# A change to a kernel

A Trainium2 kernel in Tile. Each change is traced through the code before it is run; then its result is given, and at the end why.

## The inputs

From the reference program:

~~~python
D_MODEL = 1024
BATCH = 1
SEQ = 1024
DEPTH = 1
DEC_BATCH = 8
DEC_SEQ = 16
PAST_LEN = 512
CHUNK = 64
BAND_CHUNKS = 8
WINDOW = BAND_CHUNKS * CHUNK
ATT_HEADS = 16
ATT_HEAD_DIM = 64
ATT_WIDTH = ATT_HEADS * ATT_HEAD_DIM
MAX_REL = 256
SSD_WIDTH = 2 * D_MODEL
SSD_HEAD_DIM = 64
SSD_HEADS = SSD_WIDTH // SSD_HEAD_DIM
SSD_GROUPS = 4
SSD_STATE = 128
CONV_WIDTH = 4
CONV_CH = SSD_WIDTH + 2 * SSD_GROUPS * SSD_STATE
N_BRANCH = 2
EPS = 1e-6
IN_SIZES = (ATT_WIDTH, ATT_WIDTH, ATT_WIDTH, ATT_WIDTH, SSD_WIDTH, CONV_CH, SSD_HEADS, N_BRANCH * D_MODEL)
IN_DIM = sum(IN_SIZES)
IN_SPLITS = tuple(int(v) for v in np.cumsum(IN_SIZES)[:-1])
kernel_name = "hybrid_chunkband_ssd_streaming_step"
_drawn_inputs = setup_inputs
def setup_inputs(seed: int = 0) -> dict:
    key = jax.random.key(seed)
    ks = jax.random.split(key, 32)
    f32 = jnp.float32
    rows = min(WINDOW, PAST_LEN)
    nrm = lambda k, shp, sc: jax.random.normal(k, shp, f32) * sc
    dt0 = jnp.exp(jax.random.uniform(ks[20], (DEPTH, SSD_HEADS), f32, np.log(1e-3), np.log(1e-1)))
    return {
        "x_prompt": nrm(ks[0], (BATCH, SEQ, D_MODEL), 1.0),
        "x_sample": nrm(ks[1], (DEC_BATCH, DEC_SEQ, D_MODEL), 1.0),
        "c_prompt": nrm(ks[2], (BATCH, D_MODEL), 1.0),
        "c_sample": nrm(ks[3], (DEC_BATCH, D_MODEL), 1.0),
        "cache_k": nrm(ks[4], (DEPTH, DEC_BATCH, rows, ATT_HEADS, ATT_HEAD_DIM), 1.0),
        "cache_v": nrm(ks[5], (DEPTH, DEC_BATCH, rows, ATT_HEADS, ATT_HEAD_DIM), 1.0),
        "state_conv": nrm(ks[6], (DEPTH, DEC_BATCH, CONV_WIDTH - 1, CONV_CH), 1.0),
        "state_ssm": nrm(ks[7], (DEPTH, DEC_BATCH, SSD_HEADS, SSD_HEAD_DIM, SSD_STATE), 0.5),
        "norm_g": 1.0 + nrm(ks[8], (DEPTH, D_MODEL), 0.02),
        "w_ada": nrm(ks[9], (DEPTH, D_MODEL, 3 * D_MODEL), 0.5 * D_MODEL ** -0.5),
        "b_ada": nrm(ks[10], (DEPTH, 3 * D_MODEL), 0.01),
        "w_in": nrm(ks[11], (DEPTH, D_MODEL, IN_DIM), D_MODEL ** -0.5),
        "q_norm_g": 1.0 + nrm(ks[12], (DEPTH, ATT_HEAD_DIM), 0.02),
        "k_norm_g": 1.0 + nrm(ks[13], (DEPTH, ATT_HEAD_DIM), 0.02),
        "rel_bias": nrm(ks[14], (DEPTH, ATT_HEADS, 2 * MAX_REL + 1), 0.1),
        "w_att_proj": nrm(ks[15], (DEPTH, ATT_WIDTH, D_MODEL), ATT_WIDTH ** -0.5),
        "conv_w": nrm(ks[16], (DEPTH, CONV_WIDTH, CONV_CH), CONV_WIDTH ** -0.5),
        "conv_b": nrm(ks[17], (DEPTH, CONV_CH), 0.01),
        "dt_bias": dt0 + jnp.log(-jnp.expm1(-dt0)),
        "a_log": jnp.log(jax.random.uniform(ks[18], (DEPTH, SSD_HEADS), f32, 1.0, 16.0)),
        "d_skip": 1.0 + nrm(ks[19], (DEPTH, SSD_HEADS), 0.1),
        "ssd_norm_g": 1.0 + nrm(ks[21], (DEPTH, SSD_WIDTH), 0.02),
        "w_ssd_proj": nrm(ks[22], (DEPTH, SSD_WIDTH, D_MODEL), SSD_WIDTH ** -0.5),
        "w_out": nrm(ks[23], (DEPTH, D_MODEL, D_MODEL), D_MODEL ** -0.5),
    }
def setup_inputs(seed=0):
    import zlib
    import numpy as np
    out = dict(_drawn_inputs(seed))
    spreads = {}
    factors = {'cache_k': 8.0,
     'cache_v': 7.56,
     'q_norm_g': 8.0,
     'k_norm_g': 2.81,
     'rel_bias': 8.0,
     'conv_b': 3.789,
     'd_skip': 4.985,
     'ssd_norm_g': 8.0}
    for name, (base, spread) in spreads.items():
        noise = np.random.default_rng([zlib.crc32(name.encode()), seed]).standard_normal(out[name].shape)
        drawn = base * np.exp(spread * noise) if base else spread * noise
        out[name] = __import__('jax').numpy.asarray(drawn.astype(out[name].dtype))
    for name, factor in factors.items():
        out[name] = (out[name] * factor).astype(out[name].dtype)
    return out
~~~

## The kernel

This version passes the check below. Parts that the changes do not touch are left out, as marked.

~~~python
from contextlib import ExitStack
import concourse.bass as bass
import concourse.tile as tile
from concourse import mybir
from concourse._compat import with_exitstack
F32 = mybir.dt.float32
F32R = mybir.dt.float32r
F16 = mybir.dt.float16
BF16 = mybir.dt.bfloat16
U16 = mybir.dt.uint16
I32 = mybir.dt.int32
AF = mybir.ActivationFunctionType
ALU = mybir.AluOpType
P = 128
D = 1024
KT = D // P
NP = 1024
NB = 8
NS = 16
NT = NP + NB * NS
G3 = NT // 3
NH = 16
HD = 64
NU = NH // 2
# ... lines 25 to 27 left out
NCV = 24
HALO = 3
# ... lines 30 to 57 left out
class Arena:
# ... lines 59 to 66 left out
    def set_layout(self, start, spec):
        slots = {}
        at = start
        for tag, n, size in spec:
            slots[tag] = []
            for _ in range(n):
                slots[tag].append((at, size))
                at += size
        assert at <= self.cols, at
        return slots
    def alloc(self, slots, tag, cols, cold=None):
        best = None
        for at, size in slots[tag]:
            assert cols <= size, (tag, cols, size)
            if any(a < at + size and at < a + s for a, s in self.live.items()):
# ... lines 82 to 92 left out
        if best is None:
            raise NoSlot(f"{tag}: {sorted(self.live.items())}")
# ... lines 95 to 104 left out
    def __init__(self, arena, at, cols, half=False):
        self.arena, self.at, self.cols = arena, at, cols
# ... lines 107 to 115 left out
class Order:
# ... lines 117 to 122 left out
    def __init__(self, tc, instructions, pinned, cuts, slow, fill):
        self.tc, self.slow, self.fill = tc, slow, fill
# ... lines 125 to 160 left out
    def cost(self, x):
        e, op = self.engine(x), x.opcode
        outs = [a for a in x.outs if hasattr(a, "bass_ap")]
        ins = [a for a in x.ins if hasattr(a, "bass_ap")]
        p, n, dt = self.shape(outs[0])
        m = max([n] + [self.shape(a)[1] for a in ins[:1]])
        if e == "PE":
            rows, cols = x.tile_size
            moving = self.shape(ins[0])
# ... lines 170 to 179 left out
        if e == "DVE":
# ... lines 181 to 184 left out
            elif op == "TensorScalarPtr" and len([a for a in ins if self.shape(a)[1] > 1]) < 2:
# ... lines 186 to 196 left out
    def build(self):
        units, self.of, last = [], {}, None
        for x in self.list:
            e = self.engine(x)
            if e == "PE":
# ... lines 202 to 204 left out
                if last and last["key"] == key and x.name not in self.cuts and (small or len(last["ins"]) < 3):
                    last["ins"].append(x)
                    self.of[x.name] = last
                    continue
            u = {"eng": e, "ins": [x], "i": len(units), "pred": {}, "succ": [], "key": None}
# ... lines 210 to 217 left out
        for x in self.list:
# ... lines 219 to 223 left out
            acc = [(a, False) for a in x.ins if hasattr(a, "bass_ap")] + [(a, True) for a in x.outs if hasattr(a, "bass_ap")]
# ... lines 225 to 249 left out
        for u in units:
            costs = [self.cost(x) for x in u["ins"]]
            u["busy"] = sum(c for c, _ in costs)
            u["at"] = u["i"] + self.FILL * (u["ins"][0].name in self.fill)
            u["lat"] = u["busy"] - costs[-1][0] + costs[-1][1]
            u["dma"] = u["ins"][0].opcode == "DMACopy" or u["ins"][0].opcode.startswith("DmaTranspose")
        self.tiles = tiles
        opener, members = {}, {}
        for name, (tag, us) in tiles.items():
# ... lines 259 to 268 left out
        for name, (tag, us) in members.items():
            if any(x.name in self.cuts for x in units[us[0]]["ins"]) and tag == "g":
                for j in us[1:]:
                    if units[j]["eng"] == "PE":
                        for k, kind in units[j]["pred"].items():
# ... lines 274 to 278 left out
    def run(self):
# ... lines 280 to 285 left out
        slots = {t: [0.0] * n for t, n in self.SLOTS.items()}
# ... lines 287 to 292 left out
        def add(u):
            r = safe = 0.0
            for j, kind in u["pred"].items():
                v = units[j]
                if v["eng"] == u["eng"] and not v["dma"]:
                    t = finish[j] if kind == 2 and u["eng"] != "PE" else start[j]
                    m = 0.0
                else:
                    t = finish[j] + 60
                    m = self.SAFE_DMA if v["dma"] else self.SAFE[u["eng"]]
                r = max(r, t)
                safe = max(safe, t + m)
            u["r"], u["safe"] = r, safe
            ready[u["eng"]].append(u)
# ... lines 307 to 310 left out
        while n < len(units):
# ... lines 312 to 328 left out
            assert best, ("no unit can go on", [(e, [(u["i"], u["ins"][0].name) for u in ready[e]][:4]) for e in engines])
# ... lines 330 to 372 left out
    def apply(self):
        info = mybir.DependencyInfo(mybir.DependencyClass.NoSync, mybir.DependencyReason.DATA)
        for us in self.order.values():
            xs = [x for u in us for x in u["ins"]]
# ... lines 377 to 379 left out
def trunk_kernel(ctx: ExitStack, tc: tile.TileContext, h, again):
    nc = tc.nc
    sb = ctx.enter_context(tc.tile_pool(name="sb", bufs=1))
    psd = ctx.enter_context(tc.tile_pool(name="psd", bufs=3, space=bass.MemoryType.PSUM))
    psg = ctx.enter_context(tc.tile_pool(name="psg", bufs=3, space=bass.MemoryType.PSUM))
    pss = ctx.enter_context(tc.tile_pool(name="pss", bufs=1, space=bass.MemoryType.PSUM))
    drp = ctx.enter_context(tc.tile_pool(name="drp", bufs=1, space=bass.MemoryType.DRAM))
    base = sb.tile([P, HCOLS], F32, name="arena")
    arena = Arena(base, HCOLS)
# ... lines 389 to 428 left out
    NSUM = 2
    NSLOT = 12
# ... lines 431 to 434 left out
    Z0 = Q0 + 4 * 512
    E0 = Z0 + 2 * 1024 + 5 * NT + (NSLOT + 2) * 640 + 4 * 512 + 4 * 256 + 3 * 128 + 3 * 84
    E0 = (E0 + 31) // 32 * 32
    XW = 3 * 288 + 2 * 256
    L_RAW = arena.set_layout(fixed[0], [("raw", 3, 1024)])
    L_H = arena.set_layout(H0, [("h", 16, HN)])
    L_W = arena.set_layout(W0, [("w", 4, 512)])
    L_W3 = arena.set_layout(V0, [("w", 2, 4 * NQL)])
    L_Q = arena.set_layout(Q0, [("q", 4, 512)])
    L_ATT = arena.set_layout(Z0, [("Q", 1, 16 * P), ("T", 5, NT), ("S", NSLOT, 640), ("U", 2, 640), ("K", 4, 512), ("q", 2, 256), ("d", 2, 256),
                                  ("k", 2, 128), ("p", 1, 128), ("n", 2, 36 + 3 * 16), ("t", 6, 14)])
    L_ATT["Z"] = L_ATT["T"][2:]
    L_SSD = arena.set_layout(Z0, [("X", 1, XW), ("R", 2, 1184), ("t", 8, 36), ("pad", 1, 576), ("T", 9, NT), ("Y", 1, 1184), ("H", 1, 1024),
                                  ("g", 3, G3)])
    L_SSD["T"] = L_SSD["T"] + arena.set_layout(V0, [("T", 4, NT)])["T"]
    L_SUM = arena.set_layout(E0 - NSUM * 1024, [("s", NSUM, 1024)])
    L_HEAD = dict(L_SSD, T=[x for x in L_SSD["T"] if x[0] + x[1] <= Z0 + 7 * NT])
    L_TAIL = arena.set_layout(Z0, [("T", 17, NT)])
    assert Z0 + 17 * NT + 2 * 384 <= E0
    L_WD = arena.set_layout(W0, [("w", 7, 1024)])
    L_HH = arena.set_layout(H0, [("T", 8, NT)])
    L_WQ = arena.set_layout(W0, [("w", (Z0 - W0) // 512, 512)])
    L_SM = arena.set_layout(Z0 + 17 * NT, [("e", 2, 384)])
    L_START = arena.set_layout(Z0, [("T", 11, NT), ("ada", 5, 1024), ("e", 2, 256)])
    L_START["ada"] = L_START["ada"] + arena.set_layout(E0, [("ada", 8, 1024)])["ada"]
    L_MORE = arena.set_layout(E0, [("T", 3, 1184), ("H", 1, 1024)])
    n = (HCOLS - E0 - 3 * 1184 - 1024) // 1184
    L_MORE["T"] = L_MORE["T"] + arena.set_layout(E0 + 3 * 1184 + 1024, [("T", n, 1184)])["T"]
    L_SSD["H"] = L_SSD["H"] + L_MORE["H"]
    L_V = arena.set_layout(E0, [("v", 2, NP // 2), ("pad", 1, 160)])
    L_V["v"] = L_V["v"] + arena.set_layout(E0 + 1184, [("v", 2, NP // 2)])["v"]
    L_ATT["Q"] = L_ATT["Q"] + arena.set_layout(E0 + 1184 + NP, [("Q", 1, 2048)])["Q"]
    more = arena.set_layout(E0 + 1184 + NP + 2048, [("T", 2, NT), ("S", 4, 640)])
# ... lines 468 to 470 left out
    def alloc(lay, tag, cols):
# ... lines 472 to 475 left out
        if (lay is L_SSD or lay is L_HEAD or lay is L_TAIL) and tag == "T" or lay is L_HEAD and tag == "Y":
# ... lines 477 to 494 left out
    def half():
        if not Half.free_:
            for lay, tag, n in ((L_MORE, "H", 1), (L_HH, "T", 2), (L_MORE, "T", 2), (L_TAIL, "T", 2)):
# ... lines 498 to 504 left out
            Half.free_.extend(Half(whole, b.at + i * HN) for i in range(n))
# ... lines 506 to 516 left out
    def spare():
        return sum(not any(a < at + n and at < a + s for a, s in arena.live.items()) for at, n in L_TAIL["T"] + L_MORE["T"])
# ... lines 519 to 523 left out
    def walloc(lay, tag, cols):
        while True:
            try:
                return alloc(lay, tag, cols)
            except NoSlot as x:
                blocked[0] = str(x)
                yield None
# ... lines 531 to 544 left out
    x0_ = Z0
# ... lines 546 to 549 left out
    dt, acs, dtw, dec, decs = xv
    dma = nc.sync.dma_start
    store = nc.gpsimd.dma_start
    pinned, cuts, slow, fill = set(), set(), set(), set()
    pinning = [True]
    def late(x):
        if pinning[0]:
            pinned.add(x.ins.name)
        return x
    def cut(x):
        cuts.add(x.ins.name)
    att_d = drp.tile([NU, P, NT], F32, name="att_d")
    y_d = drp.tile([NPAIR, P, NT], F32, name="y_d")
    acs_d = drp.tile([32, NT], F32, name="acs_d")
    eacs_d = drp.tile([32, NT], F32, name="eacs_d")
    gate_d = drp.tile([16, P, NT], F32, name="gate_d")
    acc_d = drp.tile([8, P, NT], F32, name="acc_d")
    att_o = drp.tile([8, P, NT], F32, name="att_o")
    def rsqrt_small(v):
        late(nc.gpsimd.memset(v[2], -0.5))
        slow.add(nc.gpsimd.tensor_tensor(v[1], v[0], v[2], ALU.pow).ins.name)
        for _ in range(2):
            nc.gpsimd.tensor_tensor(v[2], v[1], v[1], ALU.mult)
            nc.gpsimd.tensor_tensor(v[2], v[2], v[0], ALU.mult)
            nc.gpsimd.tensor_scalar(v[2], v[2], -0.5, 1.5, ALU.mult, ALU.add)
            nc.gpsimd.tensor_tensor(v[1], v[1], v[2], ALU.mult)
# ... lines 576 to 580 left out
    def job(*raw, quad=False):
        if quad:
            quads.add(len(jobs))
        jobs.append([len(parts) + i for i in range(len(raw))])
        parts.extend(raw)
# ... lines 586 to 593 left out
    def level(x, scale, keep=lambda x: x, kind="w"):
        c, n = meant[kind], x.shape[-1]
        meant[kind] += 1
        keep(nc.scalar.activation(junk[:, :n], x, AF.Square, scale=scale * n ** -0.5, accum_out=sums[:, c:c + 1]))
    def halves(hi, lo, x, scale, keep=lambda x: x):
        if scale == 1.0:
            keep(nc.scalar.activation(hi, x, AF.Copy))
            keep(nc.vector.tensor_tensor(lo, x, hi, ALU.subtract))
        else:
            keep(nc.scalar.activation(hi, x, AF.Copy, scale=scale))
            keep(nc.vector.scalar_tensor_tensor(lo, x, scale, hi, ALU.mult, ALU.subtract))
    def quad_sums(q):
        x = yield from wpair(L_SUM, "s", 1024)
        for o, b in enumerate(x):
            dma(b.ap, h["quad"][2 * q + NPLAIN + o])
        yield from pause(7000)
        a12, a11, a21, a22 = (b.ap[:, c:c + 512] for b in x for c in (0, 512))
        for out, a, b in ((a22, a21, a22), (a21, a11, a21), (a11, a22, a11), (a12, a11, a12)):
            fill.add(nc.vector.tensor_tensor(out, a, b, ALU.add).ins.name)
            yield from pause(900)
        s = sum_d[q].rearrange("p (s o c) -> p s o c", o=2, c=512)
        for o, b in ((1, x[0]), (0, x[1])):
            store(s[:, :, o], b.ap.rearrange("p (s c) -> p s c", c=512))
        stored(*x)
    def quad_split(i):
        if i not in wsplit:
            bufs = []
            try:
                for _ in range(7):
                    bufs.append(alloc(L_WQ, "w", 1024))
            except NoSlot:
                for b in bufs:
                    b.free()
# ... lines 627 to 702 left out
    NPLAIN = 8
# ... lines 704 to 712 left out
    gate_w.extend(h["wall"][i] for i in range(at, 85))
    for i in range(NPLAIN):
        job(gate_w[i])
    NQ_G = (16 - NPLAIN) // 2
    NQUAD = NQ_G + 16
    sum_d = [drp.tile([P, 2048], F32, name=f"sum{q}_d") for q in range(NQUAD)]
    for q in range(NQUAD):
        job(h["quad"][2 * q + NPLAIN], h["quad"][2 * q + 1 + NPLAIN], sum_d[q][:, 1024:], sum_d[q][:, :1024], quad=True)
# ... lines 721 to 785 left out
        yield from product(5, fore, first=False)
# ... lines 787 to 795 left out
        yield from product(6, fore, first=False)
# ... lines 797 to 904 left out
    late(nc.scalar.activation(silc, ct_.ap, AF.Tanh, scale=0.5))
# ... lines 906 to 909 left out
    hhi = [alloc(L_H, "h", NT) for _ in range(KT)]
    hlo = [alloc(L_H, "h", NT) for _ in range(KT)]
    hops = list(zip(hhi, hlo))
# ... lines 913 to 940 left out
    def mod_sum(p2, me, js, late=late):
        for i, j in enumerate(js):
            late(nc.tensor.matmul(p2[:, 9 * i:9 * i + 9], me[:, i * P:(i + 1) * P], sel4, start=True, stop=True))
# ... lines 944 to 958 left out
    def mod_b(k):
        p2 = p2s[k] = pg(18)
        me = ms.pop(k)
        mod_sum(p2, me.ap, (k, 8 + k))
        me.free()
    def mod_c(k):
        p2 = p2s.pop(k)
        late(nc.scalar.activation(m3[:, k, :], p2[:, :9], AF.Identity, bias=par["b_ada"][:, k:k + 1]))
        late(nc.scalar.activation(a3[:, k, :], p2[:, 9:18], AF.Identity, scale=par["norm_g"][:, k:k + 1],
                                  bias=par["b_ada"][:, 8 + k:9 + k]))
# ... lines 969 to 974 left out
    def h_samples(k):
# ... lines 976 to 978 left out
        late(nc.vector.tensor_tensor(ts_, samples(x), a3[:, k, 1:].unsqueeze(2).to_broadcast([P, NB, NS]), ALU.mult))
        late(nc.vector.tensor_tensor(ts_, ts_, m3[:, k, 1:].unsqueeze(2).to_broadcast([P, NB, NS]), ALU.add))
    def h_hi(k, c):
        late(nc.scalar.activation(hhi[k].r[:, c], xs_in[k].ap[:, c], AF.Identity, scale=a3[:, k, 0:1], bias=m3[:, k, 0:1]))
    def h_rest(k):
        x, t = xs_in[k], ht[k]
        late(nc.scalar.activation(t.ap[:, :NP], x.ap[:, :NP], AF.Identity, scale=a3[:, k, 0:1], bias=m3[:, k, 0:1]))
        x.free()
    def h_smp(k):
        late(nc.scalar.activation(hhi[k].r[:, NP:], ht[k].ap[:, NP:], AF.Copy))
    def h_low(k):
        late(nc.vector.tensor_tensor(hlo[k].r, ht[k].ap, hhi[k].ap, ALU.subtract))
    first = []
    def z_mm(k, wpart, hop, gs=(0, 1, 2)):
        for g in gs:
            late(nc.tensor.matmul(first[g], w01[wpart].r[:, k * P:(k + 1) * P], hop[k].r[:, groups[g]],
                                  start=k == 0 and wpart == 0 and hop is hhi, stop=k == KT - 1 and hop is hlo))
# ... lines 996 to 998 left out
    def w01_low(c):
        late(nc.vector.scalar_tensor_tensor(w01[1].r[:, c], wraw[0].ap[:, c], SW, w01[0].ap[:, c], ALU.mult, ALU.subtract))
# ... lines 1001 to 1029 left out
    first.extend([sp[:, 0, :G3], sp[:, 1, :G3], psd.tile([P, G3], F32, tag="d", name=nm("d"))])
# ... lines 1031 to 1124 left out
    def pause(t):
        yield from until(clock[0] + t)
    def stored(*bufs):
        def wait():
            yield from pause(9000)
            for b in bufs:
                b.free()
        urgent.append(wait())
# ... lines 1133 to 1215 left out
    def attention(u):
# ... lines 1217 to 1254 left out
        def prelude():
            bias = []
            for i, (t0, n) in enumerate(((0, 4), (4, 4), (8, 1))):
# ... lines 1258 to 1267 left out
                nc.gpsimd.tensor_tensor(x, x, v[1].unsqueeze(2).to_broadcast([P, w, HD]), ALU.mult)
                yield from pause(2600 + 190 * w + 640 * n)
                if i == 0:
# ... lines 1271 to 1275 left out
                    for e in range(2):
                        b = yield from walloc(lay, "S", 640)
                        dma(b.ap, h["bias"][2 * u + e])
                        bias.append(b)
                if i < 2:
                    tok = slice(t0 * P, (t0 + n) * P)
                    for j, (hi, lo) in enumerate(((qh, ql), (kh, kl))):
# ... lines 1283 to 1290 left out
                        nc.vector.scalar_tensor_tensor(lo.r[:, tok], ps, g, hi.ap[:, tok], ALU.mult, ALU.subtract)
# ... lines 1292 to 1294 left out
                else:
# ... lines 1296 to 1312 left out
                    stored(ko)
                    qk.free()
                    nb.free()
                    st["bias"] = bias
# ... lines 1317 to 1327 left out
        def exps(ps, sm_):
            for e, p in enumerate(ps):
                nc.scalar.activation(p, p, AF.Exp, bias=sm_[:, 4 + e:5 + e], scale=-1.0, accum_out=sm_[:, 6 + e:7 + e])
        def negated(p, least, ps, bap, most=3.0e38):
            late(nc.vector.tensor_tensor_reduce(p, ps, bap, -1.0, most, ALU.add, ALU.min, least))
        def prompt():
# ... lines 1334 to 1336 left out
            v, z, bias = (st[n] for n in ("v", "z", "bias"))
# ... lines 1338 to 1341 left out
            def turn(m):
# ... lines 1343 to 1355 left out
                for e in range(2):
# ... lines 1357 to 1360 left out
                    nc.vector.scalar_tensor_tensor(y[:, n * P:], p, r[:, e:e + 1], y[:, :n * P], ALU.mult, ALU.subtract)
# ... lines 1362 to 1401 left out
            for pieces, js in ROUNDS:
# ... lines 1403 to 1434 left out
                for m, c, w, k, o in pieces:
                    n = min(m, 4) + 1
                    sm_ = mins[m].ap
                    for e in range(2):
                        x, at = place[m][e]
                        b = bias[e].ap[:, (5 - n) * P + c:(5 - n) * P + c + w]
                        i = 4 if c + w == n * P else 0
                        negated(x.ap[:, at + c:at + c + w], sm_[:, i + e:i + e + 1], banks[k][e][:, o:o + w], b,
                                sm_[:, e:e + 1] if c else 3.0e38)
                    t += 4.4 * w
                    if c + w == n * P:
# ... lines 1446 to 1449 left out
                        if m == 7:
                            for x in st["ops"] + bias:
# ... lines 1452 to 1536 left out
    def conv_gen(i, lay, res):
        r = yield from walloc(lay, "R", RW)
        rs = r.ap[:, HALO + NP:RW].rearrange("p (b c) -> p b c", c=HALO + NS)
        nc.gpsimd.memset(r.ap[:, 0:HALO], 0.0)
        sc = yield from walloc(lay, "t", NB * HALO)
        dma(sc.ap, h["sconv"][i])
        nc.gpsimd.tensor_copy(rs[:, :, 0:HALO], sc.ap.rearrange("p (b c) -> p b c", c=HALO))
        sc.free()
# ... lines 1545 to 1552 left out
        def conv():
# ... lines 1554 to 1557 left out
            store(h["out_conv"][i], co.ap)
            stored(co)
            y = yield from walloc(lay, "Y", RW)
            n = RW - HALO
            w4 = cwh.rearrange("p (i j) -> p i j", j=4)
            yc = y.ap[:, :n]
            nc.scalar.activation(yc, r.ap[:, 0:n], AF.Identity, scale=w4[:, i, 0:1], bias=cbh[:, i:i + 1])
            yield from pause(1300)
            for j in range(1, 4):
                nc.vector.scalar_tensor_tensor(yc, r.ap[:, j:j + n], w4[:, i, j:j + 1], yc, ALU.mult, ALU.add)
# ... lines 1568 to 1578 left out
    def dt_gen():
        yield from ready(lambda: att_left[0] <= 2 and v_open[0])
        d = yield from walloc(L_HEAD, "T", NT)
        dts["x"] = yield from walloc(L_SSD, "X", XW)
        b3 = lambda x: x.unsqueeze(1).to_broadcast([P, 9, 32])
# ... lines 1584 to 1589 left out
        nc.scalar.activation(e, a, AF.Exp, scale=-1.0)
# ... lines 1591 to 1602 left out
        late(nc.scalar.activation(nega, par["a_log"], AF.Exp))
# ... lines 1604 to 1609 left out
        nc.scalar.activation(acs, pa[:, :288], AF.Copy)
# ... lines 1611 to 1613 left out
        nc.scalar.activation(dec, pe[:, :256], AF.Exp)
        yield 1000
        yield from pause(600)
        nc.vector.tensor_tensor(y, pe[:, :288], acs, ALU.subtract)
        m = a[:, :256].rearrange("p (b e) -> p b e", e=32)
        nc.vector.tensor_tensor(m, x[:, 256:].unsqueeze(1).to_broadcast([P, NB, 32]),
                                bmask.unsqueeze(2).to_broadcast([P, NB, 32]), ALU.mult)
        yield from pause(900)
        nc.scalar.activation(y, y, AF.Exp)
        nc.vector.tensor_tensor(dtw, dt, y, ALU.mult)
        pm = pg()
        nc.tensor.matmul(pm[:, :256], ones, a[:, :256], start=True, stop=True)
        nc.scalar.activation(decs, pm[:, :256], AF.Exp)
        yield 430
        for j in range(3):
            pt = pg()
            n = min(4, 9 - 4 * j)
            for s in range(n):
                c = 4 * j + s
                nc.tensor.transpose(pt[:32, s * P:(s + 1) * P], acs[:, c * 32:(c + 1) * 32], ident)
# ... lines 1634 to 1637 left out
        nc.scalar.activation(ex.ap[:32, :], d.ap[:32, :], AF.Exp)
# ... lines 1639 to 1643 left out
    def gate_dense(**how):
        i = ngate[0]
        ngate[0] += 1
        def ev(o, g, tok, ps):
            t = yield from walloc(L_SSD, "g", G3)
            nc.scalar.activation(t.ap, ps, AF.Tanh, scale=(0.5 - i % 2) / SW)
            store(gate_d[i][:, tok], t.ap)
            stored(t)
# ... lines 1652 to 1654 left out
        res = grp[g] = {"b": [], "c": [], "sq": None}
        yield from conv_gen(16 + g, lay, res["b"])
        yield from conv_gen(20 + g, lay, res["c"])
    def group_lat(g):
        yield from ready(lambda: g in grp and grp[g]["c"] and att_left[0] == 0)
        res = grp[g]
        bt, ct = res["b"][0][0], res["c"][0][0]
        tok = yield from walloc(L_SSD, "T", NT)
        cbm = yield from walloc(L_SSD, "T", NT)
# ... lines 1664 to 1666 left out
        dma(cbm.ap.bitcast(U16).rearrange("p (i k) -> p i k", k=P), tok.ap.bitcast(U16), transpose=True)
        yield from pause(TURN + 1000)
        nc.vector.tensor_copy(words(tok, 0, 9), planes(cbm, 0, 9))
        yield from pause(1800)
        for j in range(3):
# ... lines 1672 to 1677 left out
            m = (upper if j < 2 else upperb).unsqueeze(1).to_broadcast([P, n, P])
            nc.vector.tensor_tensor(cbm.ap[:, c].rearrange("p (s l) -> p s l", l=P),
                                    pc[:, :n * P].rearrange("p (s l) -> p s l", l=P), m, ALU.mult)
            yield 213 * n
        bt.free()
        res["ct"], res["tok"], res["cbm"] = ct, tok, cbm
    ssd_all = [True] + [False] * NPAIR
    def ssd(p):
        st = {}
        g = p // PPG
        lay = L_SSD
        hds = (2 * p, 2 * p + 1)
        a4 = acs.rearrange("p (c e) -> p c e", e=32)
        d4 = dt.rearrange("p (c e) -> p c e", e=32)
        w4 = dtw.rearrange("p (c e) -> p c e", e=32)
        e4 = dec.rearrange("p (c e) -> p c e", e=32)
        s4 = decs.rearrange("p (b e) -> p b e", e=32)
        def dense_gen():
            res = st["x"] = []
            lay = L_SSD if p else L_HEAD
            while p > AHEAD and not ssd_all[p - AHEAD]:
                blocked[0] = "pairs ahead"
                yield None
# ... lines 1701 to 1711 left out
        def prelude():
            yield from ready(lambda: "go" in st and "t" in dts and ssd_all[p] and "cbm" in grp[g])
            res = grp[g]
            yield from until(dts["t"])
            me = []
            for hd in hds:
                a = yield from walloc(lay, "T", NT)
                dma(a.ap, acs_d[hd:hd + 1].to_broadcast([P, NT]))
                me.append(a)
            eb = yield from walloc(lay, "T", NT)
            for e in range(2):
                dma(eb.ap[e * HD:(e + 1) * HD], eacs_d[hds[e]:hds[e] + 1].to_broadcast([HD, NT]))
            h0 = yield from walloc(lay, "H", NP)
            dma(h0.ap, h["h0"][p])
            yield from pause(7000)
            for e in range(2):
                for c in range(9):
                    cs = slice(c * P, (c + 1) * P)
                    nc.scalar.activation(me[e].ap[:, cs], me[e].ap[:, cs], AF.Relu, scale=-1.0,
                                         bias=a4[:, c, hds[e]:hds[e] + 1])
                    if c % 3 == 2:
                        yield from pause(1100)
                nc.scalar.activation(me[e].ap, me[e].ap, AF.Exp, scale=-1.0)
                yield from pause(1300)
                nc.vector.tensor_tensor(me[e].ap, me[e].ap, res["cbm"].ap, ALU.mult)
                yield from pause(1000)
            st["me"] = me, eb, h0, clock[0] + 1500
        def main():
            yield from ready(lambda: ssd_all[p] and "z" in st and "cbm" in grp[g] and "t" in dts and st["x"])
            x, tx = st["x"][0]
            z = st["z"]
            res = grp[g]
            tokb, ct = res["tok"], res["ct"]
            xd = yield from walloc(lay, "T", NT)
            xw = yield from walloc(lay, "T", NT)
            hst = yield from walloc(lay, "T", NP)
            if p % PPG == PPG - 1:
                nb = yield from walloc(lay, "t", 36)
            yield from until(max(tx, dts["t"]))
            nc.scalar.activation(planes(xw, 0, 9), words(x, 0, 9), AF.Copy)
            yield from pause(2500)
            dma(xd.ap.bitcast(U16).rearrange("p (i k) -> p i k", k=P), xw.ap.bitcast(U16), transpose=True)
            yield from pause(TURN + 1000)
            nc.vector.tensor_copy(words(xw, 0, 9), planes(xd, 0, 9))
            yield from pause(1800)
            v4 = lambda t: t.rearrange("p (c e d) -> p c e d", e=2, d=HD)
            for dst, sc in ((xd, d4), (xw, w4)):
                f = sc[:, :, 2 * p:2 * p + 2].unsqueeze(3).to_broadcast([P, 9, 2, HD])
                nc.vector.tensor_tensor(v4(dst.ap), v4(xw.ap), f, ALU.mult)
                yield from pause(1300)
            yield from ready(lambda: "me" in st)
            me, eb, h0, tm = st["me"]
            ssd_all[p + 1] = True
            xm = yield from walloc(L_ST, "x", 2 * P)
            nc.gpsimd.tensor_tensor(xm.ap.rearrange("p (i n) -> p i n", n=P), xw.ap[:, NP:].unsqueeze(1).to_broadcast([P, 2, P]),
                                    bmask2.unsqueeze(2).to_broadcast([P, 2, P]), ALU.mult)
            yield from pause(1500)
            for j in range(2):
                ps = pg()
                for s in range(4):
                    c = 4 * j + s
                    nc.tensor.matmul(ps[:, s * P:(s + 1) * P], tokb.ap[:, c * P:(c + 1) * P], xw.ap[:, c * P:(c + 1) * P],
# ... lines 1774 to 1786 left out
            store(h["out_hp"][p], hst.ap[:, 7 * P:])
# ... lines 1788 to 1791 left out
            for j in range(3):
                n = min(4, 9 - 4 * j)
                ps = sp[:, j, :] if j < 2 else pg()
                for s in range(n):
                    c = 4 * j + s
                    cs = slice(c * P, (c + 1) * P)
                    for e in range(2):
                        he = slice(e * HD, (e + 1) * HD)
                        nc.tensor.matmul(ps[he, s * P:(s + 1) * P], xd.ap[:, c * P + e * HD:c * P + e * HD + HD], me[e].ap[:, cs],
# ... lines 1801 to 1827 left out
            for t in me + [eb, xd]:
                t.free()
            stored(hst)
# ... lines 1831 to 1833 left out
            nc.vector.tensor_tensor(h4, h4, s4[:, :, 2 * p:2 * p + 2].unsqueeze(3).to_broadcast([P, NB, 2, HD]), ALU.mult)
            yield from pause(1800)
            store(y_d[p], x.ap)
            nc.scalar.activation(z.ap, x.ap, AF.Square)
            stored(x)
# ... lines 1839 to 1845 left out
            xw.free()
# ... lines 1847 to 1861 left out
            store(h["out_hs"][p], h0.ap)
            stored(h0)
            if p % PPG == PPG - 1:
                s = res["sq"]
                for t in (tokb, res["cbm"], res["ct"]):
                    t.free()
                yield from pause(4500)
                r0 = drp.tile([1, NT], F32, name=nm("ya"))
                r1 = res["r"] = drp.tile([1, NT], F32, name=nm("yb"))
# ... lines 1871 to 1875 left out
    def gates_dense():
        for i in range(NPLAIN):
            yield from gate_dense()
        for i in range(NPLAIN, 16, 2):
            def ev(o, t, y, b, i=i):
# ... lines 1881 to 1884 left out
                store(gate_d[i + o][:, t * HT:(t + 1) * HT], b.ap)
                stored(b)
            yield from quad_dense(h_ops, ev, last=i == 14, wide=i == NPLAIN)
# ... lines 1888 to 1899 left out
    def halved(x, n, scale):
        b = yield from (whalf() if n == HT else place())
        hi, lo = b.r[:, :n], b.r[:, n:2 * n]
        nc.scalar.activation(hi, x, AF.Copy, scale=scale)
        yield from pause(900)
        nc.vector.scalar_tensor_tensor(lo, x, scale, hi, ALU.mult, ALU.subtract)
# ... lines 1906 to 1909 left out
    def differences(ta, tb, got, scale):
        b11, b12, b21, b22 = quarters(ta, tb)
        nc.vector.tensor_tensor(b11, b11, b12, ALU.subtract)
        nc.vector.tensor_tensor(b12, b22, b12, ALU.subtract)
        nc.vector.scalar_tensor_tensor(b22, b11, -1.0, b22, ALU.mult, ALU.subtract)
        nc.vector.scalar_tensor_tensor(b21, b22, -1.0, b21, ALU.mult, ALU.subtract)
# ... lines 1916 to 1932 left out
            for x in self.x:
                x.free()
    h_ops, att_ops, out_ops = [], [], []
    ssd_ops = [[], []]
    def h_pieces():
        yield from ready(lambda: ssd_all[NPAIR])
        for j in range(0, KT, 2):
            ts = []
            for k in (j, j + 1):
                t = yield from walloc(L_TAIL, "T", NT)
                nc.vector.tensor_tensor(t.ap, hhi[k].ap, hlo[k].ap, ALU.add)
                ts.append(t)
                yield from pause(1400)
            for x in quarters(*ts):
                level(x, 1.0, kind="h")
            ba, bb = (Both(hhi[k], hlo[k]) for k in (j, j + 1))
            got = {0: (hhi[j].r[:, :HT], hlo[j].r[:, :HT], ba, 1)}
            for q in range(2):
                c = slice(q * HT, q * HT + HT)
                got[1 + q] = hhi[j + 1].r[:, c], hlo[j + 1].r[:, c], bb, 2
            yield from differences(*ts, got, 1.0)
            h_ops.append(got)
    def att_prep():
# ... lines 1956 to 1965 left out
    def ssd_prep():
        yield from ready(lambda: len(att_ops) == 4)
        for g in range(NG):
            yield from room(5)
            rb = yield from walloc(L_TAIL, "T", NT)
            dma(rb.ap, grp[g]["r"].to_broadcast([P, NT]))
# ... lines 1972 to 2003 left out
    def att_dense():
        for c in range(0, 8, 2):
            def ev(o, t, y, b, c=c):
# ... lines 2007 to 2012 left out
                store(att_o[c + o][:, t * HT:(t + 1) * HT], g.ap[:, t * HT:(t + 1) * HT])
                if (o, t) in ((0, 1), (1, 0)):
                    stored(g)
            yield from quad_dense(att_ops, ev, last=c == 6, wide=c == 0)
            done_to["ga"][0] = c + 2
    def ssd_dense(s):
        for c in range(0, 8, 2):
            def first(o, t, y, b, c=c):
# ... lines 2021 to 2024 left out
                store(acc_d[c + o][:, t * HT:(t + 1) * HT], b.ap)
                stored(b)
# ... lines 2027 to 2052 left out
    def mod_gate():
        yield from ready(lambda: len(att_ops) >= 1)
        for i in range(2):
# ... lines 2056 to 2065 left out
            me = ws[0].ap[:, :512]
            nc.scalar.activation(me, ps, AF.Copy)
# ... lines 2068 to 2073 left out
            mod_sum(p2, me, js, free)
# ... lines 2075 to 2080 left out
    def verdict():
# ... lines 2082 to 2095 left out
        nc.vector.tensor_reduce(good[:, n:n + k], h4, mybir.AxisListType.X, ALU.max)
        nc.vector.tensor_reduce(good[:, n + k:n + 2 * k], h4, mybir.AxisListType.X, ALU.min)
        nc.vector.scalar_tensor_tensor(good[:, q:n], good[:, n + k:n + 2 * k], 64.0, good[:, n:n + k], ALU.mult, ALU.subtract)
        nc.vector.tensor_scalar(good[:, q:n], good[:, q:n], 0.0, None, ALU.is_ge)
        nc.vector.tensor_reduce(good[:, n:n + 1], good[:, :n], mybir.AxisListType.X, ALU.min)
# ... lines 2101 to 2103 left out
    def out_dense():
        for c in range(0, 8, 2):
# ... lines 2106 to 2110 left out
            def ev(o, t, y, b, c=c, xs=xs):
                x = xs[o]
                m = m3[:, 16 + c + o, :]
                for at, n, y_ in y:
# ... lines 2115 to 2117 left out
                    if a + n == NP:
                        y3 = y_[:, n:].rearrange("p (b s) -> p b s", s=NS)
                        nc.vector.tensor_tensor(y3, y3, m[:, 1:].unsqueeze(2).to_broadcast([P, NB, NS]), ALU.mult)
# ... lines 2121 to 2128 left out
    def head_dense():
        yield from group_dense(0, L_HEAD)
    items = [attention(u) for u in range(NU)]
    items.append((head_dense(), [], [dt_gen(), group_lat(0)], 0.78))
    for p in range(NPAIR):
        g = p // PPG
        if p % PPG == 0 and p:
            items.append((group_dense(g, L_SSD), [], [group_lat(g)], 0.5))
        items.append(ssd(p))
        items[-1][1].extend(quad_sums(q) for q in range(NQUAD * p // 15, min(NQUAD, NQUAD * (p + 1) // 15)))
    items.append((gates_dense(), [h_pieces(), att_prep()], [], 0.5))
    items.append((att_dense(), [tile_loads(4, ("ga", gate_d, 0)), ssd_prep(), mod_gate()], [], 0.5))
    items.append((ssd_dense(0), [], [], 0.5))
    items.append((ssd_dense(1), [tile_loads(3, ("acc", acc_d, 0), ("gs", gate_d, 8), ("att", att_o, 0))], [], 0.5))
    items.append((out_dense(), [], [], 0.5))
    run(items)
    order = Order(tc, list(nc.cur_bb.bb.instructions), pinned, cuts, slow, fill)
    order.build()
    order.run()
    order.apply()
@with_exitstack
def general_kernel(ctx: ExitStack, tc: tile.TileContext, h):
    nc = tc.nc
    sb = ctx.enter_context(tc.tile_pool(name="sb", bufs=1))
    psd = ctx.enter_context(tc.tile_pool(name="psd", bufs=3, space=bass.MemoryType.PSUM))
    psg = ctx.enter_context(tc.tile_pool(name="psg", bufs=3, space=bass.MemoryType.PSUM))
    pss = ctx.enter_context(tc.tile_pool(name="pss", bufs=1, space=bass.MemoryType.PSUM))
    drp = ctx.enter_context(tc.tile_pool(name="drp", bufs=1, space=bass.MemoryType.DRAM))
    base = sb.tile([P, FCOLS], F32, name="arena")
    arena = Arena(base, FCOLS)
# ... lines 2159 to 2215 left out
    Z0 = fixed[0] + 2 * 1024
    XW = 3 * 288 + 2 * 256
    L_RAW = arena.set_layout(fixed[0], [("raw", 2, 1024)])
    L_ATT = arena.set_layout(Z0, [("Q", 1, 16 * P), ("T", 5, NT), ("S", 10, 640), ("U", 2, 640), ("K", 4, 512), ("q", 1, 256), ("d", 1, 256),
                                  ("k", 1, 128), ("p", 1, 128), ("n", 2, 36 + 3 * 16), ("t", 6, 14)])
    L_ATT["Z"] = L_ATT["T"][2:]
    L_SSD = arena.set_layout(Z0, [("X", 1, XW), ("R", 2, 1184), ("t", 8, 36), ("pad", 1, 576), ("T", 9, NT), ("Y", 1, 1184), ("H", 1, 1024),
                                  ("g", 3, G3)])
    L_HEAD = dict(L_SSD, T=[x for x in L_SSD["T"] if x[0] + x[1] <= Z0 + 7 * NT])
    L_START = arena.set_layout(Z0, [("T", 11, NT), ("ada", 5, 1024), ("e", 2, 256)])
    L_TAIL = arena.set_layout(Z0, [("T", 15, NT)])
    L_SM = arena.set_layout(Z0 + 15 * NT, [("e", 2, 384)])
    L_H = rarena.set_layout(H0, [("h", 16, NT)])
# ... lines 2229 to 2239 left out
    def alloc(lay, tag, cols, cold=None):
# ... lines 2241 to 2245 left out
        if lay is L_SSD and tag == "H":
# ... lines 2247 to 2256 left out
        if (lay is L_SSD or lay is L_HEAD or lay is L_TAIL) and tag == "T" or lay is L_HEAD and tag == "Y":
# ... lines 2258 to 2266 left out
    def walloc(lay, tag, cols):
        while True:
            try:
                return alloc(lay, tag, cols)
            except NoSlot as x:
                blocked[0] = str(x)
                yield None
# ... lines 2274 to 2287 left out
    x0_ = Z0
# ... lines 2289 to 2292 left out
    dt, acs, dtw, dec, decs = xv
    dma = nc.sync.dma_start
    store = nc.gpsimd.dma_start
    late = tc.keep_in_program_order
    att_d = drp.tile([NU, P, NT], F32, name="att_d")
    y_d = drp.tile([NPAIR, P, NT], F32, name="y_d")
    acs_d = drp.tile([32, NT], F32, name="acs_d")
    eacs_d = drp.tile([32, NT], F32, name="eacs_d")
    gate_d = drp.tile([16, P, NT], F32, name="gate_d")
# ... lines 2302 to 2313 left out
    def job(*raw):
        jobs.append([len(parts) + i for i in range(len(raw))])
        parts.extend(raw)
# ... lines 2317 to 2323 left out
    def w_split(i, keep=lambda x: x, cold=None):
# ... lines 2325 to 2341 left out
        keep(nc.vector.tensor_tensor(lo.r[:, c], b.ap, hi.ap[:, c], ALU.subtract))
# ... lines 2343 to 2345 left out
    def w_split_last(i, keep):
# ... lines 2347 to 2359 left out
        for h_, f_, l_, o, r, w in pieces:
            keep(nc.scalar.activation(h_[:, o:o + w], b.ap[:, r:r + w], AF.Copy))
            keep(nc.vector.tensor_tensor(l_[:, o:o + w], b.ap[:, r:r + w], f_[:, o:o + w], ALU.subtract))
# ... lines 2363 to 2391 left out
    def w_over(i, k):
# ... lines 2393 to 2404 left out
        nc.vector.tensor_tensor(lo.r[:, c], b.ap[:, c], hi.ap[:, c], ALU.subtract)
# ... lines 2406 to 2521 left out
    late(nc.scalar.activation(silc, ct_.ap, AF.Tanh, scale=0.5))
# ... lines 2523 to 2526 left out
    hhi = [alloc(L_H, "h", NT) for _ in range(KT)]
    hlo = [alloc(L_H, "h", NT) for _ in range(KT)]
# ... lines 2529 to 2557 left out
    def mod_sum(p2, me, js, late=late):
# ... lines 2559 to 2575 left out
    def mod_b(k):
        p2 = p2s[k] = pg(18)
        me = ms.pop(k)
        mod_sum(p2, me.ap, (k, 8 + k))
        me.free()
    def mod_c(k):
        p2 = p2s.pop(k)
        late(nc.scalar.activation(m3[:, k, :], p2[:, :9], AF.Identity, bias=par["b_ada"][:, k:k + 1]))
        late(nc.scalar.activation(a3[:, k, :], p2[:, 9:18], AF.Identity, scale=par["norm_g"][:, k:k + 1],
                                  bias=par["b_ada"][:, 8 + k:9 + k]))
# ... lines 2586 to 2646 left out
    first.extend([sp[:, 0, :G3], sp[:, 1, :G3], psd.tile([P, G3], F32, tag="d", name=nm("d"))])
# ... lines 2648 to 2741 left out
    def pause(t):
        yield from until(clock[0] + t)
    def stored(*bufs):
        def wait():
            yield from pause(9000)
            for b in bufs:
                b.free()
        urgent.append(wait())
# ... lines 2750 to 2827 left out
    def attention(u):
# ... lines 2829 to 2860 left out
        def prelude():
            bias = []
# ... lines 2863 to 2942 left out
        def prompt():
# ... lines 2944 to 2946 left out
            v, z, bias = (st[n] for n in ("v", "z", "bias"))
# ... lines 2948 to 3133 left out
    def conv_gen(i, lay, res):
# ... lines 3135 to 3137 left out
        sc = yield from walloc(lay, "t", NB * HALO)
# ... lines 3139 to 3149 left out
        def conv():
# ... lines 3151 to 3158 left out
            w4 = cwh.rearrange("p (i j) -> p i j", j=4)
# ... lines 3160 to 3186 left out
        nc.scalar.activation(e, a, AF.Exp, scale=-1.0)
# ... lines 3188 to 3251 left out
        res = grp[g] = {"b": [], "c": [], "sq": None, "st": None}
        yield from conv_gen(16 + g, lay, res["b"])
        yield from conv_gen(20 + g, lay, res["c"])
    def group_lat(g):
# ... lines 3256 to 3258 left out
        res = grp[g]
        bt, ct = res["b"][0][0], res["c"][0][0]
        tok = yield from walloc(L_SSD, "T", NT)
        cbm = yield from walloc(L_SSD, "T", NT)
# ... lines 3263 to 3283 left out
    def ssd(p):
# ... lines 3285 to 3287 left out
        hds = (2 * p, 2 * p + 1)
        a4 = acs.rearrange("p (c e) -> p c e", e=32)
        d4 = dt.rearrange("p (c e) -> p c e", e=32)
        w4 = dtw.rearrange("p (c e) -> p c e", e=32)
# ... lines 3292 to 3312 left out
        def prelude():
# ... lines 3314 to 3316 left out
            me = []
# ... lines 3318 to 3327 left out
            for e in range(2):
                for c in range(9):
                    cs = slice(c * P, (c + 1) * P)
                    nc.scalar.activation(me[e].ap[:, cs], me[e].ap[:, cs], AF.Relu, scale=-1.0,
                                         bias=a4[:, c, hds[e]:hds[e] + 1])
# ... lines 3333 to 3336 left out
                nc.vector.tensor_tensor(me[e].ap, me[e].ap, res["cbm"].ap, ALU.mult)
                yield from pause(1000)
            st["me"] = me, eb, h0, clock[0] + 1500
        def main():
# ... lines 3341 to 3345 left out
            xd = yield from walloc(lay, "T", NT)
            xw = yield from walloc(lay, "T", NT)
# ... lines 3348 to 3357 left out
            v4 = lambda t: t.rearrange("p (c e d) -> p c e d", e=2, d=HD)
# ... lines 3359 to 3363 left out
            me, eb, h0, tm = st["me"]
# ... lines 3365 to 3415 left out
            for j in range(3):
                n = min(4, 9 - 4 * j)
                ps = sp[:, j, :] if j < 2 else pg()
                for s in range(n):
                    c = 4 * j + s
                    cs = slice(c * P, (c + 1) * P)
# ... lines 3422 to 3569 left out
    def mod_gate():
        yield from ready(lambda: len(gates) >= 2)
        for i in range(2):
# ... lines 3573 to 3581 left out
            me = ws[0].ap[:, :512]
# ... lines 3583 to 3618 left out
    items = [attention(u) for u in range(NU)]
# ... lines 3620 to 3631 left out
def trunk(tc, h):
    nc = tc.nc
    with tc.tile_pool(name="again", bufs=1) as pool:
# ... lines 3635 to 3639 left out
def kernel(**inputs):
# ... lines 3641 to 3662 left out
        .reshape(KT, P, 256).transpose(1, 0, 2).reshape(P, 2048) for k in range(KT)]))
# ... lines 3664 to 3705 left out
    bias = rb[:, np.clip(q_ + 512 - k_, -256, 256) + 256].copy()
# ... lines 3707 to 3726 left out
    sc = f["state_conv"][0].reshape(NB, HALO, NCV, P)
# ... lines 3728 to 3776 left out
~~~

## The check

Each version is built for the chip and then run in the instruction-level simulator with its race detector on. The run must end, and the outputs must be finite and agree with the reference within bounds. A version can fail by a data race, a semaphore race, a deadlock, NaN or inf, wrong values, a read of memory that it has not written, or a refusal by the build. The simulator fills memory that was never written with NaN and refuses most reads of bytes that still belong to an earlier tile. Tile gives a tile its slot at its first write; tiles of one tag take their slots in the order in which the code first writes them, while other ready work may be reordered; a deadlock over slots is found when the kernel is built. The race detector takes semaphore waits and drains, with what follows from them, as order. Queue order serves between TensorE's matmuls and transposes, except in the row-tile case below; on another engine it does not order a compute instruction's write after an earlier compute instruction's read, whatever the distance. It also counts as data races, when nothing orders them, two engines on one PSUM bank and 32-partition quadrant, reads included; two matmuls from different row tiles of one tiling mode into one bank and quadrant; and two Pool instructions in which different Q7 cores both read or both write the same 16 partitions, the cores being counted from each operand's start partition. A wait on an engine's compute instruction covers its earlier compute instructions. Most reads of SBUF or PSUM bytes last written under another tensor's name are refused, padding included.

## Change 1, to the kernel above

~~~diff
--- before.py
+++ after.py
@@ -1621,6 +1621,12 @@
         yield from pause(900)
         nc.scalar.activation(y, y, AF.Exp)
         nc.vector.tensor_tensor(dtw, dt, y, ALU.mult)
+        nc.vector.tensor_scalar(x, dt, 1e-35, None, ALU.max)
+        nc.scalar.activation(y, x, AF.Ln)
+        nc.scalar.activation(e, y, AF.Exp, scale=-1.0)
+        nc.vector.tensor_tensor(e, e, x, ALU.mult)
+        nc.vector.scalar_tensor_tensor(y, e, -1.0, y, ALU.add, ALU.add)
+        nc.vector.tensor_tensor(dt, y, acs, ALU.subtract)
         pm = pg()
         nc.tensor.matmul(pm[:, :256], ones, a[:, :256], start=True, stop=True)
         nc.scalar.activation(decs, pm[:, :256], AF.Exp)
@@ -1687,7 +1693,6 @@
         g = p // PPG
         lay = L_SSD
         hds = (2 * p, 2 * p + 1)
-        a4 = acs.rearrange("p (c e) -> p c e", e=32)
         d4 = dt.rearrange("p (c e) -> p c e", e=32)
         w4 = dtw.rearrange("p (c e) -> p c e", e=32)
         e4 = dec.rearrange("p (c e) -> p c e", e=32)
@@ -1727,13 +1732,10 @@
             for e in range(2):
                 for c in range(9):
                     cs = slice(c * P, (c + 1) * P)
-                    nc.scalar.activation(me[e].ap[:, cs], me[e].ap[:, cs], AF.Relu, scale=-1.0,
-                                         bias=a4[:, c, hds[e]:hds[e] + 1])
+                    nc.scalar.activation(me[e].ap[:, cs], me[e].ap[:, cs], AF.Exp, bias=d4[:, c, hds[e]:hds[e] + 1])
                     if c % 3 == 2:
                         yield from pause(1100)
-                nc.scalar.activation(me[e].ap, me[e].ap, AF.Exp, scale=-1.0)
-                yield from pause(1300)
-                nc.vector.tensor_tensor(me[e].ap, me[e].ap, res["cbm"].ap, ALU.mult)
+                nc.vector.scalar_tensor_tensor(me[e].ap, me[e].ap, 3e38, res["cbm"].ap, ALU.min, ALU.mult)
                 yield from pause(1000)
             st["me"] = me, eb, h0, clock[0] + 1500
         def main():
@@ -1755,10 +1757,10 @@
             nc.vector.tensor_copy(words(xw, 0, 9), planes(xd, 0, 9))
             yield from pause(1800)
             v4 = lambda t: t.rearrange("p (c e d) -> p c e d", e=2, d=HD)
-            for dst, sc in ((xd, d4), (xw, w4)):
-                f = sc[:, :, 2 * p:2 * p + 2].unsqueeze(3).to_broadcast([P, 9, 2, HD])
-                nc.vector.tensor_tensor(v4(dst.ap), v4(xw.ap), f, ALU.mult)
-                yield from pause(1300)
+            f = w4[:, :, 2 * p:2 * p + 2].unsqueeze(3).to_broadcast([P, 9, 2, HD])
+            nc.vector.tensor_tensor(v4(xd.ap), v4(xw.ap), f, ALU.mult)
+            xd, xw = xw, xd
+            yield from pause(1300)
             yield from ready(lambda: "me" in st)
             me, eb, h0, tm = st["me"]
             ssd_all[p + 1] = True
~~~

### Trace

1. Hunks in order.
 - dt_gen: six added instructions on `x`, `y`, `e` and `dt`. The last one overwrites `dt`. No PSUM, tag or slot changes.
 - ssd(p): the `a4` view goes.
 - prelude: the Relu with bias `a4` becomes an Exp with bias `d4`. The whole-tile Exp goes, and the multiply by `cbm` becomes `min 3e38`, then `mult`.
 - main: the product with `d4` goes. The weighted copy is written to `xd`, then the names swap.

2. Do the scratch views clash in dt_gen? `d` is one "T" buffer of 1152 columns, enough for four 288-column views. The matmul after the added lines reads `a[:, :256]`, and no added line writes `a`. The last printed reader of the old `x` is `x[:, 256:].unsqueeze(1)`, above the insertion. `y` was consumed by `dtw`, also above. `e` and `y` are rewritten before each new read, and `dt` was written for `dtw`. How the four views are cut is in left-out lines, but the printed uses agree with disjoint ones.

3. Who orders these six? They alternate Vector and Scalar. The Trainium skill's Vector page says that the automatic DRAIN after each Vector op does not make a same-engine read-after-write safe and that a semaphore removes the stale read. Here Tile generates the semaphores from tracked accesses, including write-after-read on `dt` behind `dtw`. No critical section encloses them.

4. Is the logarithm right? `x = max(dt, 1e-35)`, `y = ln x`, `e = exp(-y) * x`, then `y = (e - 1) + y`. That is one Newton step. At the clamp, exp(80.6) is about 1e35, which is finite. Finally `dt = ln dt - acs`. The operands are [P, 288] SBUF tensors and immediates, legal for both engines.

5. Does anything still need the old `dt`? Its printed readers are `dtw` (earlier), and `d4` in main (removed). The prelude's bias is now the intended reader. It waits for `"t" in dts`, as does main; the line that sets that key is left out, but `until(dts["t"])` uses it as a finishing time. Lines 1801 to 1861 are partly left out, so another use of `a4` or `d4` there cannot be excluded, and none is printed.

6. Does the formula carry over? Before: `Relu(-row + col)`, then `Exp(scale=-1)`, giving exp(min(0, row - col)). After: exp(row + ln dt - col), which is dt_col times exp(row - col). The unscaled `xd` then gives the same product in `matmul(ps[he, ...], xd.ap[...], me[e].ap[:, cs]`, since the column is the contraction partition. For row at or after col, row - col is not positive, because `acs` falls along a chunk; the Relu was inactive there. The valid triangle agrees.

7. Run the swap. After `tensor_copy(words(xw, 0, 9), planes(xd, 0, 9))`, the `xw` buffer holds token-major x. The new product writes the other buffer with dtw times x, so after `xd, xw = xw, xd`, `xw` is weighted and `xd` raw. `xm` and the state matmul read `xw`: weighted, as before. Both are whole [P, 1152] buffers, written fully. A raw operand made through `words` already feeds a matmul: `tokb`. The frees remain one each: `[eb, xd]` first, `xw` later. The allocations are unchanged.

8. What happens in the masked triangle, without the Relu? Take chunk c, row l = 0, col s = 127: row - col is minus the decay summed over tokens 1 to 127, a positive number. The old code clamped it to 0 before any exponential. The new code exponentiates it. How large is it? `dt_bias` inverts softplus of dt0 between 1e-3 and 1e-1, and `a_log` gives rates from 1 to 16. A raw dt projection of about unit spread raises the mean dt to roughly 1.6 dt0. A head with dt0 = 0.08 and rate 12 sums to about 127 * 0.13 * 12 = 198. ln dt takes off only two or three. fp32 exp overflows above 88.7, so `me` receives +inf there. Overflow needs dt0 * rate above about 0.45; with 32 heads drawn log-uniformly in dt0 and uniformly in rate, around four are expected to exceed it. A draw with none is improbable.

9. Does the next line close it? `scalar_tensor_tensor(..., 3e38, cbm, ALU.min, ALU.mult)` turns inf into 3e38, and `cbm` is zero in the mask, because `pc` was multiplied by `upper` or `upperb`. 3e38 * 0 is 0, so the later matmul sees finite values and the result is right. The infinity nevertheless stands as the stored output of the ScalarE Exp in SBUF for the interval between the two instructions. The Trainium skill confirms that large positive inputs leave the exp range, but does not say whether a simulator stops on it. The failure class covers an infinity on the way, and nothing clamps the argument before Exp writes.

10. Middle and last chunks: c = 4 behaves as c = 0. c = 8 uses sample blocks of 16 tokens; a comparable head sums to about 25, which is finite.

11. Remaining places. The removed pauses only move emission times. The prelude's PSUM use is nil, so no bank conflict arises. The bias is a [P, 1] pointer per partition, the same form as the old `a4` bias. Subtracting `acs` in advance costs a rounding of about 1e-5 relative for sums near 200, harmless.

12. Weighing: dependencies, slots and algebra hold. The one certain-looking event is +inf written by Exp in the masked triangle of strongly decaying heads. If only final outputs were tested for finiteness, the min would make this pass, and that uncertainty is large. An infinity on the way is the forecast, with a pass as the main alternative.

Verdict before the run: it produces NaN or inf (chance of passing: 42 in 100).

### Result

The version produced NaN or inf.

~~~text
NonfiniteError: dt.float32@arena_73_set+32192:[[51904, 128], [1, 128]]_acted has 6 nonfinite elements, 0.03662109375%
~~~

## Trying a fix

Steps 8 and 9 found it. The [128, 128] operand fits one prelude chunk Exp; 6 of 16384 elements is the message's 0.0366 percent. A bad `d4` bias would spoil whole rows of 128. The sum must be bounded before Exp, since `min 3e38` comes afterwards.

~~~diff
--- before.py
+++ after.py
@@ -1733,5 +1733,6 @@
                 for c in range(9):
                     cs = slice(c * P, (c + 1) * P)
-                    nc.scalar.activation(me[e].ap[:, cs], me[e].ap[:, cs], AF.Exp, bias=d4[:, c, hds[e]:hds[e] + 1])
+                    nc.vector.tensor_scalar(me[e].ap[:, cs], me[e].ap[:, cs], d4[:, c, hds[e]:hds[e] + 1], 80.0, ALU.add, ALU.min)
+                    nc.scalar.activation(me[e].ap[:, cs], me[e].ap[:, cs], AF.Exp)
                     if c % 3 == 2:
                         yield from pause(1100)
~~~

Exp now sees at most 80, so it writes at most about 5.5e34, and the zeros of `cbm` erase that. On the valid triangle the sum stays near or below `ln dt`, far under 80, so no value moves. The new Vector step works in place and Tile orders it before Exp; no slot or PSUM is added. What remains is a hidden use of the old `dt` or of scaled `xd` in left-out lines. Chance of passing: 83 in 100.

The patched version passed the check.

The run bears out the bound: with the sum capped at 80 before Exp, the check passes, though the patched version was not run on a chip. The patch cures the overflow and keeps the folded `ln dt` and the name swap. It gives up the bias fused into Exp, adding one Vector instruction per chunk. `min 3e38` is now redundant, since Exp writes at most about 5.5e34. No run tested its removal.

## Why change 1 failed

The deciding rule is that the simulator rejects a non-finite result of the activation itself, before the next instruction can remove it. That rule comes from the message. Before the change, `AF.Relu, scale=-1.0` with bias `a4` followed by `AF.Exp, scale=-1.0` kept the argument at or below zero, masked places included.

By the code a chip would get zero in the masked places if its Exp gives +Inf or a finite value there, and then only the checker objects; not run.

The trace in hindsight. The forecast was right. Step 8 decided it, by following the masked triangle without the Relu. Its numbers recount: 127 * 0.13 * 12 is 198; 127 * 1.6 * 0.45 is 91, less two or three for ln dt, about 88.7; the draws give about 4.1 of 32 heads above 0.45. Step 3 says that the six added instructions alternate Vector and Scalar; their order is Vector, Scalar, Scalar, then Vector three times, which changes nothing in its conclusion. Step 9 left open whether the simulator stops on an infinity that the next instruction removes; the message settles that it does. The unit spread of the projection in step 8 is a guess. Steps 2, 5 and 10 rest partly on left-out lines, the sample-block mask among them. The patched version passed with the new `dt` and the swap in place, so the check shows no harm from another use in the lines that step 5 could not see.

To carry over. When a change drops a clamp before an exponential and relies on a later min and mask, bound the argument over the masked elements too, since this simulator rejects a non-finite activation result before the next instruction can remove it.
